# A change to a kernel

A Trainium2 kernel in raw Bass. Each change is traced through the code before it is run; then its result is given, and at the end why.

## The inputs

From the reference program:

~~~python
D_MODEL = 1024
BATCH = 1
SEQ = 256
DEPTH = 1
DA_HEADS = 4
DA_HEAD_DIM = 64
DA_WIDTH = DA_HEADS * 2 * DA_HEAD_DIM
SB_HEADS = 8
SB_HEAD_DIM = 64
SB_WIDTH = SB_HEADS * SB_HEAD_DIM
ROPE_THETA = 10000.0
Q_BLOCK = 128
IN_SIZES = (DA_WIDTH, DA_WIDTH, DA_WIDTH, SB_WIDTH, SB_WIDTH, SB_WIDTH, D_MODEL, D_MODEL)
IN_WIDTH = 3 * DA_WIDTH + 3 * SB_WIDTH + 2 * D_MODEL
N_EXPERTS = 32
TOP_K = 4
D_FF = D_MODEL
SWIGLU_LIMIT = 7.0
SWIGLU_ALPHA = 1.702
MOE_BLOCK = 256
NORM_EPS = 1e-5
kernel_name = "hybrid_diffattn_stickbreak_moe"
_drawn_inputs = setup_inputs
def setup_inputs(seed: int = 0) -> dict:
    key = jax.random.key(seed)
    ks = jax.random.split(key, 24)
    f32 = jnp.float32
    L, D, E, F = DEPTH, D_MODEL, N_EXPERTS, D_FF
    def nrm(k, shape, scale):
        return jax.random.normal(k, shape, f32) * scale
    return {
        "x": nrm(ks[0], (BATCH, SEQ, D), 1.0),
        "norm_mix_g": 1.0 + nrm(ks[1], (L, D), 0.01),
        "w_in": nrm(ks[2], (L, D, IN_WIDTH), D ** -0.5),
        "lambda_q1": nrm(ks[3], (L, DA_HEAD_DIM), 0.1),
        "lambda_k1": nrm(ks[4], (L, DA_HEAD_DIM), 0.1),
        "lambda_q2": nrm(ks[5], (L, DA_HEAD_DIM), 0.1),
        "lambda_k2": nrm(ks[6], (L, DA_HEAD_DIM), 0.1),
        "da_subln_g": 1.0 + nrm(ks[7], (L, 2 * DA_HEAD_DIM), 0.01),
        "w_da_out": nrm(ks[8], (L, DA_WIDTH, D), DA_WIDTH ** -0.5),
        "w_sb_out": nrm(ks[9], (L, SB_WIDTH, D), SB_WIDTH ** -0.5),
        "w_o": nrm(ks[10], (L, D, D), D ** -0.5),
        "norm_ffn_g": 1.0 + nrm(ks[11], (L, D), 0.01),
        "w_router": nrm(ks[12], (L, D, E), D ** -0.5),
        "b_router": nrm(ks[13], (L, E), 0.01),
        "w_gate": nrm(ks[14], (L, E, D, F), D ** -0.5),
        "b_gate": nrm(ks[15], (L, E, F), 0.01),
        "w_up": nrm(ks[16], (L, E, D, F), D ** -0.5),
        "b_up": nrm(ks[17], (L, E, F), 0.01),
        "w_down": nrm(ks[18], (L, E, F, D), F ** -0.5),
        "b_down": nrm(ks[19], (L, E, D), 0.01),
        "norm_final_g": 1.0 + nrm(ks[20], (D,), 0.01),
    }
def setup_inputs(seed=0):
    import zlib
    import numpy as np
    out = dict(_drawn_inputs(seed))
    spreads = {}
    factors = {'lambda_q2': 25.781,
     'da_subln_g': 3.667,
     'b_gate': 21.592,
     'b_up': 31.649,
     'b_down': 51.857,
     'norm_final_g': 200.0,
     'norm_ffn_g': 3.603,
     'b_router': 2.703}
    for name, (base, spread) in spreads.items():
        noise = np.random.default_rng([zlib.crc32(name.encode()), seed]).standard_normal(out[name].shape)
        drawn = base * np.exp(spread * noise) if base else spread * noise
        out[name] = __import__('jax').numpy.asarray(drawn.astype(out[name].dtype))
    for name, factor in factors.items():
        out[name] = (out[name] * factor).astype(out[name].dtype)
    return out
~~~

## The kernel

This version passes the check below. Parts that the changes do not touch are left out, as marked.

~~~python
from contextlib import ExitStack
import numpy as np
import concourse.bass as bass
import concourse.mybir as mybir
from concourse.alu_op_type import AluOpType as ALU
F32 = mybir.dt.float32
BF16 = mybir.dt.bfloat16
I32 = mybir.dt.int32
ACT = mybir.ActivationFunctionType
AX = mybir.AxisListType
P = 128
T = 256
NT = T // P
D = 1024
KC = D // P
HD = 64
HEADS = 8
DA_HEADS = 4
W512 = 512
E = 32
# ... lines 21 to 24 left out
PAIRS = E // 2
PAIRS_PER_ITER = 2
# ... lines 27 to 33 stand in the diff
ROWS2 = 2 * D
FIRST_COLS = T + W512
# ... lines 36 to 41 left out
Q_SCALE = HD ** -0.5
# ... lines 43 to 55 left out
    for at in (1, T + 2):
# ... lines 57 to 67 left out
class Steps:
    def __init__(self, engine, semaphore, base=0):
        self.engine, self.semaphore, self.base, self.n = engine, semaphore, base, 0
    def step(self, instruction):
        instruction.then_inc(self.semaphore, 1)
        self.n += 1
    def settle(self):
# ... lines 75 to 86 stand in the diff
HALVED = 5
def build(nc, x_d, first_d, lam_q1, lam_k1, lam_q2, lam_k2, subln_g, norm_ffn_g, w_router, b_router, b_gate, b_up,
          b_down4, norm_final_g, head_d, experts_d, const_d, out_d):
    ctx = ExitStack()
    with ctx:
        def sb(name, cols, dt=F32):
            return ctx.enter_context(nc.sbuf_tensor(name, [P, cols], dt))
        def sem(name):
            return ctx.enter_context(nc.semaphore(name))
        ring = sb("ring", SLOTS_AT_ALL * SLOT_COLS)
        def whole(s):
            at = SLOT_OF.index(s)
            return ring[:, at * SLOT_COLS:(at + 1) * SLOT_COLS]
        def unit(m):
            return ring[:, 2 * m * SLOT_COLS:2 * (m + 1) * SLOT_COLS]
        def slot(s, rows, cols):
            return whole(s).rearrange("p (c n) -> p c n", c=rows)
# ... lines 104 to 145 left out
        hT = r_a1[:, :].rearrange("p (c t) -> p c t", c=KC)
        mixT = hT
        spare = whole(0)
        b_sum3, b_sum2, b_sum4 = (spare[:, k * D:(k + 1) * D].rearrange("p (c n) -> p c n", c=4) for k in range(3))
# ... lines 150 to 157 stand in the diff
        sga = r_a2[:, :].rearrange("p (c t) -> p c t", c=KC)
        hTr = [r[:, :].rearrange("p (c t) -> p c t", c=KC) for r in (xT_r, g_r)]
        xT = xT_r[:, :].rearrange("p (c s) -> p c s", c=KC)
        kbT = r_kv[:, 0:1024].rearrange("p (c t) -> p c t", c=4)
        vb3 = r_kv[:, 1024:2048].rearrange("p (a n) -> p a n", a=NT)
        gfin = whole(SLOT_OF[0])[:, 0:D]
        xg = whole(SLOT_OF[0])[:, D:2 * D]
        qaT = r_qa[:, 1024:2048].rearrange("p (c t) -> p c t", c=4)
        sgb = r_qa[:, :].rearrange("p (c t) -> p c t", c=KC)
        braw = r_ob[:, 0:2 * BQ].rearrange("p (w n) -> p w n", w=2)
        bpart = [r[:, lo:lo + BQ].bitcast(BF16).rearrange("p (w n) -> p w n", w=2)
# ... lines 169 to 174 stand in the diff
        aT = r_w[:, 4 * BLOCKS:8 * BLOCKS].rearrange("p (h n) -> p h n", h=4)
        pb = r_w[:, 0:HEADS * BLOCKS].rearrange("p (h n) -> p h n", h=HEADS)
# ... lines 177 to 210 left out
        left = carve(r_va, W512 + 72, NT * (E + 4)).rearrange("p (a e) -> p a e", a=NT)
# ... lines 212 to 216 left out
        sq_junk = r_va[:, 0:W512].bitcast(BF16)
        ones_row = sb("ones_row", 2)[:, :]
# ... lines 219 to 224 stand in the diff
        slot_loaded = [sem(f"slot_loaded{s}") for s in range(SLOTS_AT_ALL)]
        unit_loaded = [sem(f"unit_loaded{m}") for m in range(UNITS)]
        third_even = sem("third_even")
        ld_first, last_rows = [sem(f"ld_first{c}") for c in range(KC)], sem("last_rows")
        load_used = sem("load_used")
        early_rows, first_rows_used = sem("early_rows"), sem("first_rows_used")
        early_half = [sem(f"early_half{p}") for p in range(HALVED)]
# ... lines 232 to 234 left out
        ld_bd4, ld_gfin, ld_bias, ld_bias3 = sem("ld_bd4"), sem("ld_gfin"), sem("ld_bias"), sem("ld_bias3")
        ld_gffn = sem("ld_gffn")
        stored = sem("stored")
        const_cast, zeroed = sem("const_cast"), sem("zeroed")
        dve_own, act_own = sem("dve_own"), sem("act_own")
        rstd_ready = sem("rstd_ready")
        squared, summed, sum_spread, rooted, hg_ready, h_ready = (sem(n) for n in (
# ... lines 242 to 250 stand in the diff
        da_s, da_read, da_nm, da_e, da_w = sem("da_s"), sem("da_read"), sem("da_nm"), sem("da_e"), sem("da_w")
        da_t, da_wt, da_o, da_ssq = sem("da_t"), sem("da_wt"), sem("da_o"), sem("da_ssq")
        da_var, da_std, on_ready, tro, oT_act, oT_dve = (sem(n) for n in (
            "da_var", "da_std", "on_ready", "tro", "oT_act", "oT_dve"))
        yb_done, ya_done, mix_ready, wo_done, x1 = (sem(n) for n in ("yb_done", "ya_done", "mix_ready", "wo_done", "x1"))
        tx_done, hTr_dve, hTr_act, rt_done = (sem(n) for n in ("tx_done", "hTr_dve", "hTr_act", "rt_done"))
# ... lines 257 to 272 left out
        head_v = head_d.rearrange("(u p) n -> u p n", p=P)
        experts_v = experts_d.rearrange("(u p) n -> u p n", p=P)
        def rounds_after_first(engine, body, before=None, resume=None):
# ... lines 276 to 288 left out
        def _(sp_):
# ... lines 290 to 305 left out
            def later_loads():
                sp_.dma_start(br[:, :], b_router[0].partition_broadcast(P)).then_inc(ld_router, 16)
                sp_.dma_start(wr3, w_router.rearrange("(c p) e -> p c e", c=KC)).then_inc(ld_router, 16)
                sp_.wait_ge(bias_parts, 5)
                for k in range(3):
                    for q in range(P // E):
# ... lines 312 to 318 stand in the diff
                    for a in range(NT):
# ... lines 320 to 332 stand in the diff
                sp_.dma_start(whole(SLOT_OF[p]), experts_v[row][:, cols]
                              ).then_inc(unit_loaded[m] if odd else slot_loaded[SLOT_OF[p]], 16)
            def load_columns(row, p, lo, hi, loaded):
                at = (p % 2) * SLOT_COLS
                sp_.dma_start(whole(SLOT_OF[p])[:, lo:hi], experts_v[row][:, at + lo:at + hi]).then_inc(loaded, 16)
# ... lines 338 to 346 left out
            def load_iteration(i, it, opening=False, closing=False):
                for q in range(PAIRS_PER_ITER):
# ... lines 349 to 351 left out
                    for m in range(UNITS):
# ... lines 353 to 362 left out
                        for p in (2 * m, 2 * m + 1):
                            if i is None and p < HALVED:
                                sp_.wait_ge(first_rows_used, p + 1)
                                load_columns(row, p, 0, SLOT_COLS // 2, early_half[p])
                                sp_.wait_ge(load_used, n * LOADS_PER_PAIR + p + 1)
# ... lines 368 to 370 left out
                            sp_.wait_ge(load_used, n * LOADS_PER_PAIR + p + 1)
                            if n == PAIRS - 1 and p == LOADS_PER_PAIR - 1:
# ... lines 373 to 381 stand in the diff
                if SLOT_OF[p] == 10:
                    load_columns(UNITS - 1, LOADS_PER_PAIR - 1, SLOT_COLS // 2, SLOT_COLS, early_rows)
            sp_.wait_ge(*slot_free[SLOT_OF[LOADS_PER_PAIR - 1]])
            load_columns(UNITS - 1, LOADS_PER_PAIR - 1, 0, SLOT_COLS // 2, unit_loaded[UNITS - 1])
            sp_.wait_ge(rt_done, 2)
            sp_.dma_start(bd4, b_down4).then_inc(ld_bd4, 16)
# ... lines 388 to 402 left out
        def _(pool):
# ... lines 404 to 415 left out
            for k in (1, 2):
                own.settle()
                own.step(nc.gpsimd.tensor_tensor(braw, braw, bpart[k - 1], ALU.subtract))
# ... lines 419 to 434 stand in the diff
                pool.wait_ge(y_added, half + 1)
                nc.gpsimd.tensor_tensor(xg[:, cols], x3[:, 0, cols], gfin[:, cols], ALU.mult).then_inc(fin_g, 1)
        @block.scalar
        def _(act):
# ... lines 439 to 450 left out
            nc.scalar.activation(roots, bank(0)[:, 0:T], ACT.Sqrt, scale=1.0 / D, bias=eps).then_inc(rooted, 1)
            act.wait_ge(lam_dot, 2)
            nc.scalar.activation(lam4[:, 2:4], lam4[:, 0:2], ACT.Exp).then_inc(lam_exp, 1)
            def wait_step(i):
                act.wait_ge(step_done, i + 1)
            def pair_banks(i):
# ... lines 457 to 468 stand in the diff
                z = bank(4, 4).rearrange("p (h n) -> p h n", h=4)
                nc.scalar.activation(left_over[:, :, 1:T + 1], z[:, :, 0:T], ACT.Sigmoid, scale=-1.0)
                nc.scalar.activation(left_over[:, :, T + 2:SEG], z[:, :, T:BLOCKS], ACT.Sigmoid,
                                     scale=-1.0).then_inc(sb_f, 1)
                nc.scalar.activation(zb, z[:, :, 0:BLOCKS], ACT.Sigmoid).then_inc(sb_beta, 1)
            def stick_turned(g):
                act.wait_ge(sb_t, g + 1)
                nc.scalar.copy(aT, bank(4, 4).rearrange("p (h n) -> p h n", h=4)[:, :, 0:BLOCKS]).then_inc(sb_aT, 1)
            def stick_out(g):
                act.wait_ge(sb_o, g + 1)
# ... lines 479 to 496 stand in the diff
                    nc.scalar.activation(pb[:, h, 0:T], pb[:, h, 0:T], ACT.Exp, bias=nmx[:, h, 0:1],
                                         accum_out=den[:, h, 0:1])
# ... lines 499 to 505 stand in the diff
                for hd, a in ((hd, a) for hd in heads for a in range(NT)):
                    c0 = (hd % 2) * T + a * P
                    junk = 2 * (hd % 2) + a
                    last = nc.scalar.activation(r_tb[:, junk * P:(junk + 1) * P], bank(6 + hd // 2)[:, c0:c0 + P],
                                                ACT.Square,
                                                accum_out=ossq[:, 2 * hd + a:2 * hd + a + 1])
# ... lines 512 to 519 stand in the diff
                nc.scalar.copy(wT[:, hd % 2, :], bank(4 + hd % 2)[:, 0:BLOCKS]).then_inc(da_wt, 1)
            head_squares((0, 1))
            act.wait_ge(da_ssq, 1)
# ... lines 523 to 528 stand in the diff
            def router_input(a, b):
# ... lines 530 to 598 left out
        def _(dve):
# ... lines 600 to 643 left out
            def wait_step(i):
                dve.wait_ge(step_done, i + 1)
            def pair_banks(i):
                return ps[:, (i % 2) * 2 * W512:((i % 2) * 2 + 2) * W512]
            wait_step(QB)
# ... lines 649 to 723 stand in the diff
                    s = bank(4 + (h + 1) % 4)
# ... lines 725 to 733 left out
            def diff_weights(heads):
                for hd in heads:
                    h1, h2 = 2 * hd, 2 * hd + 1
                    dve.wait_ge(da_e, h2 + 1)
                    own.step(nc.vector.reciprocal(rden[:, h1:h2 + 1, :], den[:, h1:h2 + 1, :]))
                    own.settle()
                    own.step(nc.vector.tensor_scalar(c2[:, hd, :], rden[:, h2, :], lamv[:, 1:2], None, ALU.mult))
                    own.settle()
                    spans = ((0, T), (T, BLOCKS))
                    for a, (lo, hi) in enumerate(spans):
                        own.step(nc.vector.tensor_scalar(pb[:, h2, lo:hi], pb[:, h2, lo:hi], c2[:, hd, a:a + 1], None,
                                                         ALU.mult))
                    own.settle()
                    for a, (lo, hi) in enumerate(spans):
                        last = nc.vector.scalar_tensor_tensor(out=pb[:, h1, lo:hi], in0=pb[:, h1, lo:hi],
# ... lines 749 to 759 stand in the diff
            own.step(nc.vector.reciprocal(orstd, ossq))
            own.settle()
            for hd in range(DA_HEADS):
                for a in range(NT):
                    c0 = (hd % 2) * T + a * P
                    last = nc.vector.tensor_scalar(on3[:, a, hd * P:(hd + 1) * P], bank(6 + hd // 2)[:, c0:c0 + P],
                                                   orstd[:, 2 * hd + a:2 * hd + a + 1], None, ALU.mult)
            last.then_inc(on_ready, 1)
# ... lines 768 to 774 stand in the diff
                                                 r_qa[:, b * W512:(b + 1) * W512], ALU.mult))
            for b in range(4):
                dve.wait_ge(ya_done, b + 1)
# ... lines 778 to 974 left out
            for a in range(NT):
# ... lines 976 to 980 left out
                for half in range(2):
                    cols = slice(half * W512, (half + 1) * W512)
                    nc.vector.scalar_tensor_tensor(out=x3[:, a, cols], in0=x3[:, a, cols], scalar=rstd[:, a:a + 1],
                                                   in1=gfin[:, cols], op0=ALU.mult, op1=ALU.mult).then_inc(fin_done, 1)
        @block.tensor
# ... lines 986 to 1039 stand in the diff
                mm(bank(0)[:, 0:T], ones, sums[0], start=True, stop=True).then_inc(sum_spread, 1)
            def project_first():
# ... lines 1042 to 1049 left out
            def stick_scores(g):
                for hh in (0, 2):
                    pair = [(2 * g + hh // 2, slice(j * HD, (j + 1) * HD), bank(4 + hh + j)) for j in range(2)]
                    for c, rows, z in pair:
                        mm(z[:, 0:T], qbT[rows, c, 0:P], kbT[rows, c, :], start=True, stop=True)
                    for c, rows, z in pair:
                        mm(z[:, T:BLOCKS], qbT[rows, c, P:T], kbT[rows, c, P:T], start=True, stop=True).then_inc(sb_z, 1)
            def stick_turn(g):
                if g == 0:
                    pe.wait_ge(ld_id, 16)
                pe.wait_ge(sb_a, g + 1)
                for hh in range(4):
                    for k in range(3):
                        last = nc.tensor.transpose(bank(4 + hh)[:, k * P:(k + 1) * P], zb[:, hh, k * P:(k + 1) * P], ident)
# ... lines 1064 to 1069 stand in the diff
                    for j, h, o in pair:
                        mm(o, vb3[:, 1, h * HD:(h + 1) * HD], aT[:, j, P:BLOCKS], start=True, stop=False)
                    for j, h, o in pair:
                        last = mm(o[:, 0:P], vb3[:, 0, h * HD:(h + 1) * HD], aT[:, j, 0:P], start=False, stop=True)
                last.then_inc(sb_o, 1)
            pe.wait_ge(zeroed, 1)
# ... lines 1076 to 1095 stand in the diff
                if g == 0:
                    pe.wait_ge(sb_ev, 2)
                else:
                    pe.wait_ge(da_read, 4)
                heads = [(slice(h * (HD // 2), (h + 1) * (HD // 2)), bank(4 + (4 * g + h + 1) % 4)) for h in range(4)]
                for keys, cols, queries in ((slice(0, T), slice(0, T), slice(0, P)),
                                            (slice(P, T), slice(T, BLOCKS), slice(P, T))):
                    for w in range(2):
                        for rows, s in heads:
                            last = mm(s[:, cols], qaT[rows, 2 * g + w, queries], kaT[rows, 2 * g + w, keys],
# ... lines 1106 to 1113 stand in the diff
                    pe.wait_ge(da_wt, hd - 1)
                else:
                    pe.wait_ge(da_read, HEADS)
# ... lines 1117 to 1120 left out
            def first_weights():
                transpose_weights(0)
                transpose_weights(1)
            def head_values(hd):
                pe.wait_ge(da_wt, hd + 1)
                o = bank(6 + hd // 2)[:, (hd % 2) * T:(hd % 2 + 1) * T]
                w = wT[:, hd % 2, :]
                v = va3[:, :, hd * P:(hd + 1) * P]
# ... lines 1129 to 1136 stand in the diff
            transpose_weights(3)
# ... lines 1138 to 1145 stand in the diff
                    for a in range(NT):
                        c0 = (hd % 2) * T + a * P
                        last = nc.tensor.transpose(bank(4 + hd // 2)[:, c0:c0 + P], on3[:, a, hd * P:(hd + 1) * P],
# ... lines 1149 to 1155 stand in the diff
                                  heads[:, c, :], start=c == 0, stop=c == 3)
                    if j % 2:
# ... lines 1158 to 1167 left out
            def router_transposes(a, halves):
                for b in halves:
                    for c in range(4):
                        lo = (4 * b + c) * P
# ... lines 1172 to 1178 left out
            def router_transposes_quarter(k):
                pe.wait_ge(x1, 3 + k)
                for c in (2 * k, 2 * k + 1):
                    last = nc.tensor.transpose(bank(7)[:, c * P:(c + 1) * P], x3[:, 1, W512 + c * P:W512 + (c + 1) * P],
# ... lines 1183 to 1189 stand in the diff
                    last = mm(bank(half), mixT[:, j, 0:P], out_weights(j, half), start=j == 0, stop=j == KC - 1)
            last.then_inc(wo_done, 1)
# ... lines 1192 to 1273 left out
            def expert_iteration(i, it, opening=False, closing=False):
                for q in range(PAIRS_PER_ITER):
# ... lines 1276 to 1278 left out
                    def loaded(m):
                        s = SLOT_OF[m]
                        if opening and q == 1 and m < HALVED:
                            pe.wait_ge(early_half[m], 16)
# ... lines 1283 to 1289 stand in the diff
                        else:
                            if m == 0:
# ... lines 1292 to 1403 left out
    for n, step in enumerate(STEP_OF_SLOT):
        c0 = STEP_COLS[step]
        if step in (QA, KA):
# ... lines 1407 to 1411 left out
    for half in range(2):
# ... lines 1413 to 1454 left out
~~~

## The check

Each version is built for the chip and then run in the instruction-level simulator with its race detector on. The run must end, and the outputs must be finite and agree with the reference within bounds. A version can fail by a data race, a semaphore race, a deadlock, NaN or inf, wrong values, a read of memory that it has not written, or a refusal by the build. The simulator fills memory that was never written with NaN and refuses most reads of bytes that still belong to an earlier tile. The race detector takes semaphore waits and drains, with what follows from them, as order. Queue order serves between TensorE's matmuls and transposes, except in the row-tile case below; on another engine it does not order a compute instruction's write after an earlier compute instruction's read, whatever the distance. It also counts as data races, when nothing orders them, two engines on one PSUM bank and 32-partition quadrant, reads included; two matmuls from different row tiles of one tiling mode into one bank and quadrant; and two Pool instructions in which different Q7 cores both read or both write the same 16 partitions, the cores being counted from each operand's start partition. A wait on an engine's compute instruction covers its earlier compute instructions. Most reads of SBUF or PSUM bytes last written under another tensor's name are refused, padding included.

## Change 1, to the kernel above

~~~diff
--- before.py
+++ after.py
@@ -27,7 +27,6 @@
 ITERS = PAIRS // PAIRS_PER_ITER
 SLOTS_AT_ALL = 12
 SLOT_COLS = 4096
-HEAD_RING = 8
 HEAD_LOADS = 14
 LOADS_PER_PAIR = 12
 LOADS_PER_ITER = PAIRS_PER_ITER * LOADS_PER_PAIR
@@ -75,12 +74,19 @@
         self.engine.wait_ge(self.semaphore, self.base + self.n)
 QB, KB, VB, QA, KA, VA, GA0, GA1, GB0, GB1 = range(10)
 STEP_OF_SLOT = [QB, KB, VB, QA, KA, VA, GA0, GA1, GB0, GB1]
-STEP_SLOT = {QB: 0, KB: 1, VB: 2, QA: 3, KA: 4, VA: 5, GA0: 6, GA1: 7, GB0: 8, GB1: 9}
+HEAD_SLOT = {1: 1, 2: 2, 3: 3, 4: 4, 5: 5, 6: 6, 7: 7, 8: 1, 9: 2, 10: 3, 11: 5, 12: 4, 13: 6}
+HEAD_BEFORE = {8: KB, 9: VB, 10: QA, 11: VA, 12: KA, 13: GA0}
+HEAD_ORDER = (1, 2, 3, 5, 6, 7, 4, 8, 9, 10, 12, 11, 13)
+SEVEN = [VB, QA, KA, VA, GA0, GA1, GB0, GB1]
+def head_turn(n):
+    return 2 if n in HEAD_BEFORE else 1
+def seven_banks(k):
+    return 0, 3 if k % 2 else 1, 2
 STEP_COLS = {QA: 0, KA: 512, VA: 1024, QB: 1536, KB: 2048, VB: 2560, GA0: 3072, GA1: 3584, GB0: 4096, GB1: 4608}
 DVE_STEPS_PER_ITER = 6
 SC_PER_PAIR = 4
 SC_AHEAD = SC_PER_PAIR - 1
-SLOT_OF = [6, 7, 0, 8, 1, 9, 2, 3, 10, 4, 5, 11]
+SLOT_OF = [7, 1, 8, 0, 2, 9, 3, 5, 10, 4, 6, 11]
 assert sorted(SLOT_OF) == list(range(SLOTS_AT_ALL))
 UNITS = LOADS_PER_PAIR // 2
 START_FILL = 8
@@ -150,8 +156,9 @@
         a_sum1, a_sum2 = (spare[:, 3 * D + k * W512:3 * D + (k + 1) * W512].rearrange("p (c t) -> p c t", c=4)
                           for k in range(2))
         a_sum3, a_sum4 = (r_o[:, k * W512:(k + 1) * W512].rearrange("p (c t) -> p c t", c=4) for k in range(2))
-        def blocks_of(w):
-            return [[w[:, 4 * i:4 * i + 4, j * T:(j + 1) * T] for j in range(2)] for i in range(2)]
+        def blocks_of(i):
+            w = slot(HEAD_SLOT[i], KC, W512)
+            return [[w[:, 4 * a:4 * a + 4, b * T:(b + 1) * T] for b in range(2)] for a in range(2)]
         g_s = o_s = g_r[:, :]
         u_s = sg_s = r_va[:, :]
         qbT = r_a2[:, 0:1024].rearrange("p (c t) -> p c t", c=4)
@@ -169,6 +176,12 @@
                  for r, lo in ((r_tb, 0), (r_wt, 0), (r_wt, BQ))]
         kaT = r_ka[:, :].rearrange("p (c t) -> p c t", c=4)
         va3 = r_va[:, :].rearrange("p (a n) -> p a n", a=NT)
+        step_out = {VB: vb3, VA: va3, QA: qaT, KA: kaT, GA0: sga[:, 0:4, :], GA1: sga[:, 4:8, :], GB0: sgb[:, 0:4, :],
+                    GB1: sgb[:, 4:8, :]}
+        def result(i, tokens, features):
+            if i in (VB, VA):
+                return step_out[i][:, tokens, features * T:(features + 1) * T].rearrange("p (f t) -> p f t", f=2)
+            return step_out[i][:, 2 * features:2 * features + 2, tokens * P:(tokens + 1) * P]
         hTm = r_va[:, :].rearrange("p (c s) -> p c s", c=KC)
         zb = r_w[:, 0:4 * BLOCKS].rearrange("p (h n) -> p h n", h=4)
         left_over = r_w[:, 4 * BLOCKS:4 * (BLOCKS + SEG)].rearrange("p (h n) -> p h n", h=4)
@@ -219,6 +232,8 @@
         ps = ctx.enter_context(nc.psum_tensor("ps", [P, 8 * W512], F32))
         def bank(b, n=1):
             return ps[:, b * W512:(b + n) * W512]
+        def seven_bank(k, g):
+            return bank(seven_banks(k)[g])[:, 0:T].rearrange("p (f t) -> p f t", f=2)
         def pair_bank(q):
             return 2 * (q % 2)
         Y_B = 4
@@ -242,9 +257,10 @@
             "squared", "summed", "sum_spread", "rooted", "hg_ready", "h_ready"))
         lam_dot, lam_exp = sem("lam_dot"), sem("lam_exp")
         step_done = sem("step_done")
-        a_sums, b_sums, seven_done, seven_first, seven_read = (sem(n) for n in (
-            "a_sums", "b_sums", "seven_done", "seven_first", "seven_read"))
-        evac = [sem(f"evac{i}") for i in range(10)]
+        a_sums, b_sums, seven_done, seven_first, seven_read, seven_left = (sem(n) for n in (
+            "a_sums", "b_sums", "seven_done", "seven_first", "seven_read", "seven_left"))
+        evac = [sem(f"evac{i}") for i in (QB, KB)]
+        gate_ready = sem("gate_ready")
         rope_done = sem("rope_done")
         sb_z, sb_gap, sb_f, sb_beta, sb_a, sb_t, sb_aT, sb_o, sb_ev = (sem(n) for n in (
             "sb_z", "sb_gap", "sb_f", "sb_beta", "sb_a", "sb_t", "sb_aT", "sb_o", "sb_ev"))
@@ -312,7 +328,7 @@
                         sp_.dma_start(bias3[k * E:(k + 1) * E, :, q * BQ:(q + 1) * BQ],
                                       bpart[k][q:P:P // E, :, :]).then_inc(ld_bias3, 16)
             load_first()
-            for n in (1, 2, 3, 5, 6, 7, 4, 9, 10, 11, 12, 8, 13):
+            for n in HEAD_ORDER:
                 if n == 2:
                     small_loads()
                 if n == 7:
@@ -320,13 +336,11 @@
                         sp_.dma_start(x3[:, a, :], x_d[a * P:(a + 1) * P, :]).then_inc(ld_x[a], 16)
                 if n == 4:
                     sp_.wait_ge(step_done, QB + 1)
-                if n == HEAD_RING + 1:
+                if n == 8:
                     later_loads()
-                if n == HEAD_RING:
-                    sp_.wait_ge(step_done, VA + 1)
-                if n > HEAD_RING:
-                    sp_.wait_ge(step_done, STEP_OF_SLOT[n - HEAD_RING] + 1)
-                sp_.dma_start(whole(n % HEAD_RING), head_v[n - 1]).then_inc(slot_loaded[n % HEAD_RING], 16)
+                if n in HEAD_BEFORE:
+                    sp_.wait_ge(step_done, HEAD_BEFORE[n] + 1)
+                sp_.dma_start(whole(HEAD_SLOT[n]), head_v[n - 1]).then_inc(slot_loaded[HEAD_SLOT[n]], 16)
             def load_half(row, p):
                 m, odd = divmod(p, 2)
                 cols = slice(odd * SLOT_COLS, (odd + 1) * SLOT_COLS)
@@ -373,9 +387,9 @@
                                 load_last(row)
                             else:
                                 load_half(row, p)
-            slot_free = {6: (step_done, GA0 + 1), 7: (step_done, GA1 + 1), 8: (da_read, HEADS), 9: (tro, 1),
-                         0: (step_done, GB0 + 1), 1: (step_done, GB1 + 1), 2: (yb_done, 4), 3: (ya_done, 4),
-                         10: (mix_ready, 4), 4: (wo_done, 2), 5: (wo_done, 4), 11: (wo_done, 4)}
+            slot_free = {7: (step_done, GA1 + 1), 1: (step_done, GB0 + 1), 8: (da_read, HEADS), 0: (step_done, GB1 + 1),
+                         2: (step_done, GB1 + 1), 9: (tro, 1), 3: (yb_done, 4), 5: (ya_done, 4),
+                         10: (mix_ready, 4), 4: (wo_done, 2), 6: (wo_done, 4), 11: (wo_done, 4)}
             for p in range(LOADS_PER_PAIR - 1):
                 sp_.wait_ge(*slot_free[SLOT_OF[p]])
                 load_half(p // 2, p)
@@ -419,16 +433,6 @@
                 own.settle()
                 own.step(nc.gpsimd.tensor_copy(bpart[k], braw))
             assert own.n == 5
-            pool.wait_ge(step_done, VB + 1)
-            pool.wait_ge(slot_loaded[STEP_SLOT[VA]], 16)
-            (b11, b12), (b21, b22) = blocks_of(slot(STEP_SLOT[VA], KC, W512))
-            nc.gpsimd.tensor_tensor(b_sum3, b22, b12, ALU.subtract).then_inc(b_sums, 1)
-            pool.wait_ge(b_sums, 5)
-            nc.gpsimd.tensor_tensor(b12, b12, b11, ALU.subtract).then_inc(b_sums, 1)
-            pool.wait_ge(b_sums, 6)
-            nc.gpsimd.tensor_tensor(b_sum2, b22, b12, ALU.subtract).then_inc(b_sums, 1)
-            pool.wait_ge(b_sums, 7)
-            nc.gpsimd.tensor_tensor(b_sum4, b21, b_sum2, ALU.subtract).then_inc(b_sums, 1)
             pool.wait_ge(ld_gfin, 16)
             for half in range(2):
                 cols = slice(half * W512, (half + 1) * W512)
@@ -457,12 +461,14 @@
                 return ps[:, (i % 2) * 2 * W512:((i % 2) * 2 + 2) * W512]
             wait_step(KB)
             nc.scalar.copy(r_kv[:, 0:1024], pair_banks(KB)).then_inc(evac[KB], 1)
-            def seven_copies(k, i, dst, g1):
+            def seven_first_copy(k):
                 act.wait_ge(seven_done, 6 * k + 1)
-                nc.scalar.copy(dst[:, 1, 0:T], bank(g1)[:, 0:T]).then_inc(seven_first, 1)
+                nc.scalar.copy(result(SEVEN[k], 1, 0), seven_bank(k, 0)).then_inc(seven_first, 1)
+            def seven_copies(k):
+                seven_first_copy(k)
                 act.wait_ge(seven_done, 6 * k + 3)
-                nc.scalar.copy(dst[:, 0, 0:T], bank(g1)[:, 0:T]).then_inc(evac[i], 1)
-            seven_copies(0, VB, vb3, 0)
+                nc.scalar.copy(result(SEVEN[k], 0, 0), seven_bank(k, 0)).then_inc(seven_left, 1)
+            seven_copies(0)
             def stick_shares(g):
                 act.wait_ge(sb_z, 4 * (g + 1))
                 act.wait_ge(sb_gap, g + 1)
@@ -479,18 +485,23 @@
                 act.wait_ge(bias_parts, 5)
                 nc.scalar.copy(obT[:, 2 * g:2 * g + 2, :], bank(4).rearrange("p (c t) -> p c t", c=2)).then_inc(sb_ev, 1)
             stick_shares(0)
+            seven_copies(1)
             stick_turned(0)
+            seven_copies(2)
             stick_out(0)
-            seven_copies(1, VA, va3, 2)
+            seven_copies(3)
             stick_shares(1)
-            def sigmoid_of(i, dst, half):
-                wait_step(i)
-                nc.scalar.activation(dst[:, 4 * half:4 * half + 4, :], pair_banks(i).rearrange("p (c t) -> p c t", c=4),
-                                     ACT.Sigmoid).then_inc(evac[i], 1)
-            sigmoid_of(GA0, sga, 0)
+            def sigmoid_of(i):
+                act.wait_ge(seven_left, SEVEN.index(i) + 1)
+                act.wait_ge(seven_read, 5 * SEVEN.index(i) + 5)
+                nc.scalar.activation(step_out[i], step_out[i], ACT.Sigmoid).then_inc(gate_ready, 1)
+            seven_copies(4)
+            seven_copies(5)
+            sigmoid_of(GA0)
             stick_turned(1)
-            sigmoid_of(GA1, sga, 1)
             stick_out(1)
+            seven_copies(6)
+            sigmoid_of(GA1)
             def diff_exp(heads):
                 for h in heads:
                     act.wait_ge(da_nm, h + 1)
@@ -499,7 +510,7 @@
                     nc.scalar.activation(pb[:, h, T:BLOCKS], pb[:, h, T:BLOCKS], ACT.Exp, bias=nmx[:, h, 1:2],
                                          accum_out=den[:, h, 1:2]).then_inc(da_e, 1)
             diff_exp(range(0, 4))
-            sigmoid_of(GB0, sgb, 0)
+            seven_copies(7)
             diff_exp(range(4, 8))
             def head_squares(heads):
                 act.wait_ge(da_o, heads[-1] + 1)
@@ -512,8 +523,6 @@
                 last.then_inc(da_ssq, 1)
             act.wait_ge(ld_bias3, 16 * 12)
             for hd in range(DA_HEADS):
-                if hd == 2:
-                    sigmoid_of(GB1, sgb, 1)
                 act.wait_ge(da_t, hd + 1)
                 if hd >= 2:
                     act.wait_ge(da_o, hd - 1)
@@ -523,6 +532,8 @@
             head_squares((2, 3))
             act.wait_ge(da_var, 1)
             nc.scalar.activation(ossq, ossq, ACT.Sqrt).then_inc(da_std, 1)
+            sigmoid_of(GB0)
+            sigmoid_of(GB1)
             act.wait_ge(tro, 1)
             nc.scalar.activation(oT[:, 0:2, :], bank(4).rearrange("p (c t) -> p c t", c=2), ACT.Copy,
                                  scale=g_sub8).then_inc(oT_act, 1)
@@ -649,75 +660,138 @@
             nc.vector.scalar_tensor_tensor(out=qbT, in0=bank(4, 4).rearrange("p (j n) -> p j n", j=4)[:, :, 0:T],
                                            scalar=Q_SCALE, in1=inv_rms.unsqueeze(1).to_broadcast([P, 4, T]),
                                            op0=ALU.mult, op1=ALU.mult).then_inc(evac[QB], 1)
-            dve.wait_ge(slot_loaded[STEP_SLOT[VB]], 16)
-            (b11, b12), (b21, b22) = blocks_of(slot(STEP_SLOT[VB], KC, W512))
-            nc.vector.tensor_tensor(b_sum3, b22, b12, ALU.subtract).then_inc(b_sums, 1)
-            dve.wait_ge(b_sums, 1)
-            nc.vector.tensor_tensor(b12, b12, b11, ALU.subtract).then_inc(b_sums, 1)
-            dve.wait_ge(b_sums, 2)
-            nc.vector.tensor_tensor(b_sum2, b22, b12, ALU.subtract).then_inc(b_sums, 1)
-            dve.wait_ge(b_sums, 3)
-            nc.vector.tensor_tensor(b_sum4, b21, b_sum2, ALU.subtract).then_inc(b_sums, 1)
-            def seven_adds(k, i, dst, g2, g3):
-                left, right = slice(0, T), slice(T, 2 * T)
+            def block_sums(k):
+                i = SEVEN[k]
+                (b11, b12), (b21, b22) = blocks_of(i)
+                dve.wait_ge(slot_loaded[HEAD_SLOT[i]], 16 * head_turn(i))
+                nc.vector.tensor_tensor(b12, b12, b11, ALU.subtract).then_inc(b_sums, 1)
+                if k:
+                    dve.wait_ge(seven_done, 6 * k - 4)
+                dve.wait_ge(b_sums, 4 * k + 1)
+                nc.vector.tensor_tensor(b_sum2, b22, b12, ALU.subtract).then_inc(b_sums, 1)
+            def later_sums(k):
+                (b11, b12), (b21, b22) = blocks_of(SEVEN[k])
+                if k:
+                    dve.wait_ge(seven_done, 6 * k)
+                dve.wait_ge(b_sums, 4 * k + 2)
+                nc.vector.tensor_tensor(b_sum3, b_sum2, b11, ALU.subtract).then_inc(b_sums, 1)
+                nc.vector.tensor_tensor(b_sum4, b21, b_sum2, ALU.subtract).then_inc(b_sums, 1)
+            def add_second(k):
+                i = SEVEN[k]
                 dve.wait_ge(seven_first, k + 1)
-                for at, b, onto, into in ((2, g2, dst[:, 1, left], dst[:, 0, right]),
-                                          (4, g2, dst[:, 1, left], dst[:, 1, right]),
-                                          (5, g3, dst[:, 1, right], dst[:, 1, right]),
-                                          (6, g2, dst[:, 1, left], dst[:, 1, left]),
-                                          (7, g3, dst[:, 0, right], dst[:, 0, right])):
-                    if at < 7:
-                        dve.wait_ge(seven_done, 6 * k + at)
-                    else:
-                        wait_step(i)
-                    if at == 5:
-                        dve.wait_ge(seven_read, 5 * k + 2)
-                    nc.vector.tensor_tensor(into, bank(b)[:, 0:T], onto, ALU.add).then_inc(seven_read, 1)
-                dve.wait_ge(seven_read, 5 * k + 5)
-                nc.vector.engine_nop().then_inc(evac[i], 1)
-            seven_adds(0, VB, vb3, 1, 2)
+                dve.wait_ge(seven_done, 6 * k + 2)
+                nc.vector.tensor_tensor(result(i, 0, 1), seven_bank(k, 1), result(i, 1, 0), ALU.add).then_inc(seven_read, 1)
+            def add_fourth(k):
+                i = SEVEN[k]
+                dve.wait_ge(seven_done, 6 * k + 4)
+                nc.vector.tensor_tensor(result(i, 1, 1), seven_bank(k, 1), result(i, 1, 0), ALU.add).then_inc(seven_read, 1)
+            def add_fifth(k):
+                i = SEVEN[k]
+                dve.wait_ge(seven_done, 6 * k + 5)
+                dve.wait_ge(seven_read, 5 * k + 2)
+                nc.vector.tensor_tensor(result(i, 1, 1), seven_bank(k, 2), result(i, 1, 1), ALU.add).then_inc(seven_read, 1)
+            def add_sixth(k):
+                i = SEVEN[k]
+                dve.wait_ge(seven_done, 6 * k + 6)
+                nc.vector.tensor_tensor(result(i, 1, 0), seven_bank(k, 1), result(i, 1, 0), ALU.add).then_inc(seven_read, 1)
+            def add_last(k):
+                i = SEVEN[k]
+                wait_step(i)
+                nc.vector.tensor_tensor(result(i, 0, 1), seven_bank(k, 2), result(i, 0, 1), ALU.add).then_inc(seven_read, 1)
+            block_sums(0)
+            later_sums(0)
+            add_second(0)
+            block_sums(1)
+            add_fourth(0)
+            add_fifth(0)
+            add_sixth(0)
+            later_sums(1)
+            add_last(0)
             dve.wait_ge(ld_const, 16 * 3)
             dve.wait_ge(const_cast, 1)
-            def stick_weights(g):
+            def stick_gaps(g):
                 if g:
                     dve.wait_ge(sb_o, g)
                 own.settle()
                 nc.vector.memset(left_over[:, :, 0:1], 0.0)
                 nc.vector.memset(left_over[:, :, T + 1:T + 2], 0.0).then_inc(sb_gap, 1)
+            def stick_scan(g, heads):
                 dve.wait_ge(sb_gap, g + 1)
                 dve.wait_ge(sb_f, g + 1)
-                for hh in range(4):
+                for hh in heads:
                     own.step(nc.vector.tensor_tensor_scan(left_over[:, hh, 1:SEG], left_over[:, hh, 1:SEG],
                                                           seed[:, 1:SEG], 0.0, ALU.mult, ALU.add))
+            def stick_weights(g):
                 own.settle()
                 dve.wait_ge(sb_beta, g + 1)
                 nc.vector.tensor_tensor(zb[:, :, 0:T], zb[:, :, 0:T], left_over[:, :, 0:T], ALU.mult)
                 nc.vector.tensor_tensor(zb[:, :, T:BLOCKS], zb[:, :, T:BLOCKS], left_over[:, :, T + 1:SEG - 1],
                                         ALU.mult).then_inc(sb_a, 1)
-            def rotate(i, dst, scale):
-                wait_step(i)
-                x4 = pair_banks(i).rearrange("p (g w t) -> p g w t", g=2, w=2)
+            def rotate(i, scale):
+                dst = step_out[i]
+                dve.wait_ge(seven_left, SEVEN.index(i) + 1)
+                dve.wait_ge(seven_read, 5 * SEVEN.index(i) + 5)
+                x4 = dst.rearrange("p (g w) t -> p g w t", g=2)
                 turned = r_tb.rearrange("p (g w t) -> p g w t", g=2, w=2)
                 cos, sin = rope_t[:, 0:T], rope_t[:, T:2 * T]
                 own.settle()
-                nc.vector.scalar_tensor_tensor(out=dst, in0=pair_banks(i).rearrange("p (c t) -> p c t", c=4),
-                                               scalar=scale, in1=cos.unsqueeze(1).to_broadcast([P, 4, T]),
-                                               op0=ALU.mult, op1=ALU.mult)
                 for w in range(2):
-                    last = nc.vector.scalar_tensor_tensor(out=turned[:, :, w, :], in0=x4[:, :, 1 - w, :],
-                                                          scalar=(-scale, scale)[w],
-                                                          in1=sin.unsqueeze(1).to_broadcast([P, 2, T]), op0=ALU.mult,
-                                                          op1=ALU.mult)
-                last.then_inc(evac[i], 1)
-                dve.wait_ge(evac[i], 1)
+                    own.step(nc.vector.scalar_tensor_tensor(out=turned[:, :, w, :], in0=x4[:, :, 1 - w, :],
+                                                            scalar=(-scale, scale)[w],
+                                                            in1=sin.unsqueeze(1).to_broadcast([P, 2, T]), op0=ALU.mult,
+                                                            op1=ALU.mult))
+                own.settle()
+                own.step(nc.vector.scalar_tensor_tensor(out=dst, in0=dst, scalar=scale,
+                                                        in1=cos.unsqueeze(1).to_broadcast([P, 4, T]), op0=ALU.mult,
+                                                        op1=ALU.mult))
+                own.settle()
                 own.step(nc.vector.tensor_tensor(dst, dst, r_tb.rearrange("p (c t) -> p c t", c=4), ALU.add))
                 nc.vector.engine_nop().then_inc(rope_done, 1)
+            stick_gaps(0)
+            add_second(1)
+            stick_scan(0, range(4))
+            add_fourth(1)
+            add_fifth(1)
             stick_weights(0)
+            block_sums(2)
+            add_sixth(1)
+            add_last(1)
+            later_sums(2)
+            add_second(2)
+            block_sums(3)
+            add_fourth(2)
+            add_fifth(2)
+            add_sixth(2)
+            later_sums(3)
+            add_last(2)
             dve.wait_ge(ld_bias3, 16 * 12)
-            rotate(QA, qaT, Q_SCALE)
-            rotate(KA, kaT, 1.0)
-            seven_adds(1, VA, va3, 3, 0)
+            rotate(QA, Q_SCALE)
+            add_second(3)
+            block_sums(4)
+            add_fourth(3)
+            add_fifth(3)
+            stick_gaps(1)
+            add_sixth(3)
+            later_sums(4)
+            add_last(3)
+            rotate(KA, 1.0)
+            add_second(4)
+            block_sums(5)
+            add_fourth(4)
+            add_fifth(4)
+            stick_scan(1, range(2))
+            add_sixth(4)
+            later_sums(5)
+            add_last(4)
+            stick_scan(1, range(2, 4))
+            add_second(5)
             stick_weights(1)
+            add_fourth(5)
+            add_fifth(5)
+            block_sums(6)
+            add_sixth(5)
+            later_sums(6)
+            add_last(5)
             def diff_max(heads):
                 for h in heads:
                     dve.wait_ge(da_s, h + 1)
@@ -749,11 +823,24 @@
                                                               scalar=rden[:, h1, a:a + 1], in1=pb[:, h2, lo:hi],
                                                               op0=ALU.mult, op1=ALU.add)
                     last.then_inc(da_w, 1)
-            dve.wait_ge(sb_o, 2)
+            add_second(6)
             diff_max(range(0, 4))
-            diff_weights((0, 1))
+            add_fourth(6)
+            block_sums(7)
+            add_fifth(6)
+            diff_weights((0,))
+            add_sixth(6)
+            later_sums(7)
+            add_last(6)
             diff_max(range(4, 8))
-            diff_weights((2, 3))
+            add_second(7)
+            diff_weights((1,))
+            add_fourth(7)
+            diff_weights((2,))
+            add_fifth(7)
+            add_sixth(7)
+            diff_weights((3,))
+            add_last(7)
             dve.wait_ge(da_ssq, 2)
             nc.vector.tensor_scalar(ossq, ossq, 1.0 / P, NORM_EPS, ALU.mult, ALU.add).then_inc(da_var, 1)
             dve.wait_ge(da_std, 1)
@@ -768,7 +855,7 @@
             dve.wait_ge(tro, 1)
             nc.vector.tensor_scalar(oT[:, 2:4, :], bank(5).rearrange("p (c t) -> p c t", c=2), g_sub8, None,
                                     ALU.mult).then_inc(oT_dve, 1)
-            dve.wait_ge(evac[GB1], 1)
+            dve.wait_ge(gate_ready, 4)
             for b in range(4):
                 dve.wait_ge(yb_done, b + 1)
                 own.step(nc.vector.tensor_tensor(r_qa[:, b * W512:(b + 1) * W512], bank(b),
@@ -986,54 +1073,58 @@
         def _(pe):
             mm = nc.tensor.matmul
             def wait_slot(n):
-                pe.wait_ge(slot_loaded[n % HEAD_RING], 16 * (n // HEAD_RING + (1 if n % HEAD_RING else 0)))
-            def project(i, halfway=None):
-                n = STEP_SLOT[i]
-                wait_slot(n)
-                if i in (QA, GA0):
-                    pe.wait_ge(evac[i - 1], 2)
-                if i >= 2:
-                    pe.wait_ge(evac[i - 2], 2 if i - 2 in (VB, VA) else 1)
-                w = slot(n % HEAD_RING, KC, W512)
-                b = (i % 2) * 2
+                pe.wait_ge(slot_loaded[HEAD_SLOT[n]], 16 * head_turn(n))
+            def project_keys():
+                wait_slot(KB)
+                w = slot(HEAD_SLOT[KB], KC, W512)
                 for j in range(4):
-                    if halfway and j == 2:
-                        halfway()
                     for c in range(KC):
-                        if i == KB and j == 0 and c % 4 == 0:
+                        if j == 0 and c % 4 == 0:
                             pe.wait_ge(h_ready, c // 4 + 1)
-                        wj, h = w[:, c, j * P:(j + 1) * P], hT[:, c, :]
-                        last = mm(bank(b + j // 2)[:, (j % 2) * T:(j % 2 + 1) * T], wj, h, start=c == 0,
-                                  stop=c == KC - 1)
+                        last = mm(bank(2 + j // 2)[:, (j % 2) * T:(j % 2 + 1) * T], w[:, c, j * P:(j + 1) * P],
+                                  hT[:, c, :], start=c == 0, stop=c == KC - 1)
                 last.then_inc(step_done, 1)
-            def project_by_seven(k, i):
-                n = STEP_SLOT[i]
-                wait_slot(n)
-                g1, g2, g3 = (bank(b)[:, 0:T] for b in ((0, 1, 2), (2, 3, 0))[k])
-                (b11, b_sum1), (b21, b22) = blocks_of(slot(n, KC, W512))
+            def project(k, after_first=None, after_fourth=None, after_sixth=None):
+                i = SEVEN[k]
+                wait_slot(i)
+                (b11, b_sum1), (b21, b22) = blocks_of(i)
                 a11, a12, a21, a22 = (hT[:, 4 * c:4 * c + 4, a * P:(a + 1) * P] for a in range(NT) for c in range(2))
-                def product(out, a, b, start):
-                    for c in range(4):
-                        last = mm(out, a[:, c, :], b[:, c, :], start=start and c == 0, stop=c == 3,
-                                  skip_group_check=True)
+                def product(g, a, b, start):
+                    if i in (VB, VA):
+                        for c in range(4):
+                            last = mm(seven_bank(k, g).rearrange("p f t -> p (f t)"), a[:, c, :], b[:, c, :],
+                                      start=start and c == 0, stop=c == 3, skip_group_check=True)
+                        return last
+                    for f in range(2):
+                        for c in range(4):
+                            last = mm(seven_bank(k, g)[:, f, :], b[:, c, f * P:(f + 1) * P], a[:, c, :],
+                                      start=start and f == 0 and c == 0, stop=c == 3, skip_group_check=True)
                     return last
                 if k:
-                    pe.wait_ge(evac[i - 2], 1)
-                product(g1, a11, b11, True).then_inc(seven_done, 1)
+                    pe.wait_ge(seven_left, k)
+                product(0, a11, b11, True).then_inc(seven_done, 1)
                 pe.wait_ge(a_sums, 1)
+                pe.wait_ge(b_sums, 4 * k + 2)
+                product(1, a_sum2, b_sum2, True).then_inc(seven_done, 1)
+                if after_first:
+                    after_first()
+                pe.wait_ge(seven_first, k + 1)
+                product(0, a12, b21, False).then_inc(seven_done, 1)
+                pe.wait_ge(seven_read, 5 * k + 1)
                 pe.wait_ge(b_sums, 4 * k + 3)
-                product(g2, a_sum2, b_sum2, True).then_inc(seven_done, 1)
-                pe.wait_ge(seven_first, k + 1)
-                product(g1, a12, b21, False).then_inc(seven_done, 1)
-                pe.wait_ge(seven_read, 5 * k + 1)
-                product(g2, a_sum3, b_sum3, False).then_inc(seven_done, 1)
-                pe.wait_ge(evac[i - 1], 1)
-                product(g3, a_sum1, b_sum1, True).then_inc(seven_done, 1)
+                product(1, a_sum3, b_sum3, False).then_inc(seven_done, 1)
+                if after_fourth:
+                    after_fourth()
+                if k == 0:
+                    pe.wait_ge(evac[KB], 1)
+                product(2, a_sum1, b_sum1, True).then_inc(seven_done, 1)
                 pe.wait_ge(seven_read, 5 * k + 2)
                 pe.wait_ge(b_sums, 4 * k + 4)
-                product(g2, a22, b_sum4, False).then_inc(seven_done, 1)
+                product(1, a22, b_sum4, False).then_inc(seven_done, 1)
+                if after_sixth:
+                    after_sixth()
                 pe.wait_ge(seven_read, 5 * k + 3)
-                product(g3, a_sum4, b22, False).then_inc(step_done, 1)
+                product(2, a_sum4, b22, False).then_inc(step_done, 1)
             def spread_sum():
                 pe.wait_ge(zeroed, 1)
                 pe.wait_ge(summed, 1)
@@ -1064,6 +1155,8 @@
                 last.then_inc(sb_t, 1)
             def stick_values(g):
                 pe.wait_ge(sb_aT, g + 1)
+                pe.wait_ge(seven_left, 1)
+                pe.wait_ge(seven_read, 5)
                 for hh in (0, 2):
                     pair = [(j, 4 * g + j, bank(4)[j % 2 * HD:(j % 2 + 1) * HD, (j // 2) * T:(j // 2 + 1) * T])
                             for j in (hh, hh + 1)]
@@ -1076,20 +1169,19 @@
             for _ in range(START_FILL):
                 mm(bank(1)[:, 0:P], ones, ones, start=True, stop=True)
             project_first()
-            project(KB)
-            project_by_seven(0, VB)
-            pe.wait_ge(evac[KB], 1)
+            project_keys()
+            project(0)
             stick_scores(0)
-            project(QA)
+            project(1)
             stick_turn(0)
-            project(KA)
+            project(2)
             stick_values(0)
-            project_by_seven(1, VA)
-            pe.wait_ge(sb_ev, 1)
-            stick_scores(1)
-            project(GA0)
-            stick_turn(1)
-            project(GA1)
+            def second_scores():
+                pe.wait_ge(sb_ev, 1)
+                stick_scores(1)
+            project(3, after_fourth=second_scores)
+            project(4)
+            project(5, after_fourth=lambda: stick_turn(1))
             stick_values(1)
             pe.wait_ge(rope_done, 2)
             def diff_scores(g):
@@ -1106,8 +1198,7 @@
                                       start=w == 0, stop=w == 1)
                             if cols.start and w == 1:
                                 last.then_inc(da_s, 1)
-            project(GB0, halfway=lambda: diff_scores(0))
-            diff_scores(1)
+            project(6, after_first=lambda: diff_scores(0), after_sixth=lambda: diff_scores(1))
             def transpose_weights(hd):
                 pe.wait_ge(da_w, hd + 1)
                 if hd >= 2:
@@ -1129,8 +1220,9 @@
                 mm(o[:, 0:P], w[:, 0:P], v[:, 0], start=True, stop=False)
                 mm(o[:, 0:P], w[:, P:T], v[:, 1], start=False, stop=True)
                 mm(o[:, P:T], w[:, T:BLOCKS], v[:, 1], start=True, stop=True).then_inc(da_o, 1)
-            project(GB1, halfway=first_weights)
-            pe.wait_ge(evac[VA], 2)
+            project(7, after_fourth=first_weights)
+            pe.wait_ge(seven_left, 4)
+            pe.wait_ge(seven_read, 20)
             head_values(0)
             transpose_weights(2)
             head_values(1)
@@ -1138,8 +1230,8 @@
             head_values(2)
             head_values(3)
             wait_slot(10)
-            pe.wait_ge(evac[GB0], 1)
-            pe.wait_ge(evac[GB1], 1)
+            pe.wait_ge(seven_left, 8)
+            pe.wait_ge(seven_read, 40)
             def transpose_outputs():
                 pe.wait_ge(on_ready, 1)
                 for hd in range(DA_HEADS):
@@ -1149,7 +1241,7 @@
                                                    ident)
                 last.then_inc(tro, 1)
             def project_out(n, first_bank, heads, done):
-                w = slot(n % HEAD_RING, 4, D)
+                w = slot(HEAD_SLOT[n], 4, D)
                 for j in range(KC):
                     for c in range(4):
                         last = mm(bank(first_bank + j // 2)[:, (j % 2) * T:(j % 2 + 1) * T], w[:, c, j * P:(j + 1) * P],
@@ -1183,7 +1275,7 @@
                                                ident)
                 last.then_inc(tx_done, 1)
             def out_weights(j, half):
-                return slot((12 + half) % HEAD_RING, KC, W512)[:, j, :]
+                return slot(HEAD_SLOT[12 + half], KC, W512)[:, j, :]
             for j in range(KC):
                 pe.wait_ge(mix_ready, j // 2 + 1)
                 for half in range(2):
@@ -1283,7 +1375,7 @@
                         if first_pair and m == LOADS_PER_PAIR - 1:
                             pe.wait_ge(early_rows, 16)
                         if m % 2 == 0 and (opening or closing):
-                            before = len(range(s or HEAD_RING, HEAD_LOADS, HEAD_RING)) if s < HEAD_RING else 0
+                            before = list(HEAD_SLOT.values()).count(s)
                             pe.wait_ge(slot_loaded[s], (before + (1 if opening else 3) + q) * 16)
                         elif last_pair and m == LOADS_PER_PAIR - 1:
                             pe.wait_ge(last_rows, 16)
~~~

### Trace

1. The hunks, in order.
- `HEAD_RING` goes; `HEAD_SLOT`, `HEAD_BEFORE`, `HEAD_ORDER`, `SEVEN` and `seven_banks` (banks 0, 1 or 3, 2) come; `SLOT_OF` is permuted.
- `blocks_of(i)` takes a step; `result` views `vb3`, `va3`, `qaT`, `kaT`, `sga`, `sgb`.
- `seven_bank`; new semaphores `seven_left`, `gate_ready`; `evac` keeps QB and KB.
- SP: load order, waits, `slot_free`.
- Pool: the VA block sums go, with their waits on `step_done`, `slot_loaded`, `b_sums`.
- ACT: `seven_copies(0..7)`; sigmoids work in place in SBUF.
- DVE: `block_sums`, `later_sums`, five adds per k; the stick code is split; `rotate` works in SBUF; `dve.wait_ge(sb_o, 2)` goes.
- PE: `project(k)` for eight steps, with hooks; `before` is recounted.

2. Counts per k: `seven_done` +6, `seven_read` +5, `b_sums` +4, `seven_first` and `seven_left` +1. `step_done` runs QB 1, KB 2, then k gives k+3, which equals i+1 since SEVEN[k] = k+2. Final waits `seven_left` 8 and `seven_read` 40 match.

3. Slots. Load n goes to `HEAD_SLOT[n]`: 8→1 (after KB), 9→2 (VB), 10→3 (QA), 11→5 (VA), 12→4 (KA), 13→6 (GA0). Each `HEAD_BEFORE` names the slot's first user. DVE reads of that slot end at `b_sums` 4k+4, awaited by PE before product 6, so `step_done` covers them. `head_turn` gives 32 for the second load, and `before` is 2 for slots 1 to 6, 1 for slot 7, 0 for slot 0. Slot 0 holds `b_sum2..4`, last read in `project(7)`; `slot_free[0]` is `step_done` 10. `SLOT_OF[0]` = 7 frees at GA1+1. The slot accounting holds.

4. Algebra. With S1 = b12−b11 and b_sum2 = b22−S1, the new `b_sum3` = b_sum2−b11 = b22−b12, the old value. The start flag for transposed steps is `start and f == 0 and c == 0`. The Trainium skill (PSUM — Partial Sum Buffer) states that the flag clears the bits of the whole bank and that a group on disjoint columns then overwrites, so f = 1 starts clean. `result` gives [P,2,128] in both forms; each add has one PSUM input.

5. `b_sum` reuse. `b_sum2` for k is written after `seven_done` 6k−4 = 6(k−1)+2, the PE read of the last one. The DVE reads of it in `later_sums(k−1)` are the other hazard. k=1: `add_second(0)` waits only `seven_done` 2, but `block_sums(1)` waits `b_sums` ≥ 5, the increment of its own first subtraction, which covers the earlier DVE instructions. `later_sums(k)` waits `seven_done` 6k, past both readers of `b_sum3` and `b_sum4`.

6. Bank 0 (g=0). Product 1 waits `seven_left` k, product 3 waits `seven_first` k+1. At k=0, bank 0 was read by ACT's `Sqrt` on `bank(0)[:, 0:T]`; `project_keys` waits `h_ready`, whose producer is left out.

7. Banks 1 and 3 (g=1). Product 2 of k starts the bank last read by `add_sixth(k−2)`, count 5(k−2)+4. PE waited `seven_read` 5(k−1)+1 in `project(k−1)`, which is larger. For k=1, bank 3 was read by the KB copy, and `evac[KB]` was awaited in `project(0)`. Product 4 waits 5k+1 (`add_second`), product 6 waits 5k+2 (`add_fourth`).

8. Bank 2 (g=2). Product 5 of k overwrites what `add_last(k−1)` read, count 5k. PE holds 5k+1 from the wait before product 4. Product 7 waits 5k+3, the `add_fifth` read. Covered for k = 0 to 7.

9. `result` accesses. Does `add_sixth`, writing (1,0), follow the reads in `add_second` and `add_fourth`? `add_fifth` waits `seven_read` 5k+2 earlier on the queue. `add_last` reads (0,1) from `add_second`, covered by the same wait. ACT wrote (1,0) before `seven_first`.

10. Aliases: `sga` shares `r_a2` with `qbT` (chunks 0:4 are columns 0:1024). GA0 results (k=4) are written after `seven_done` 25; `stick_scores(1)` runs inside `project(3)`, earlier on PE. `sgb` shares `r_qa` with `qaT` (1024:2048): GB0 writes 0:1024, GB1 (k=7) writes over `qaT` after `seven_done` 43, and `diff_scores(1)` is in `project(6)`. `r_tb` in `rotate` follows `ld_bias3`.

11. The removed `dve.wait_ge(sb_o, 2)`: `diff_max` writes `pb` over `aT`. It waits `da_s`, raised by matmuls issued after `stick_values(1)` and after `pe.wait_ge(sb_ev, 2)`. The order survives. In `stick_gaps(1)`, `sb_o` ≥ 1 still guards `left_over`.

12. Banks 4 to 7. `stick_scores(0)` lost `pe.wait_ge(evac[KB], 1)`, but `project(0)` holds it; the `qbT` write precedes `block_sums(0)` on DVE, covered by `b_sums` 2. `stick_turn(g)` waits `sb_a`, behind `sb_beta`. `stick_scores(1)` waits `sb_ev` 1; `stick_out(0)` follows `stick_turned(0)` on ACT.

13. Can the queues lock? Run k=3: PE `second_scores` needs `stick_out(0)`, placed before `seven_copies(3)`. ACT `stick_shares(1)` needs `sb_gap` 2; DVE `stick_gaps(1)` sits after `add_fifth(3)`, needing `seven_done` 23, reachable. `block_sums(2)` waits slot 4, loaded after QB. k=5: `stick_turn(1)` after product 4 needs `stick_weights(1)`, placed after `add_second(5)`; ACT runs `sigmoid_of(GA0)` (`seven_read` 25) and then `stick_turned(1)`. No cycle.

14. k=6: after product 2, `diff_scores(0)` needs `sb_ev` 2; `stick_out(1)` precedes `seven_copies(6)`. DVE `add_second(6)`, then `diff_max(0..3)`. ACT `seven_copies(6)` needs 39, `sigmoid_of(GA1)` 30, `diff_exp` `da_nm`. `block_sums(7)` needs load 9, issued after `step_done` 3. k=7: `first_weights` after product 4 needs `da_w` 2; `diff_weights((1,))` needs `da_e` 4 only. Product 3 needs `seven_first` 8; `seven_copies(7)` precedes `diff_exp(4..8)`, and `diff_weights((2,))` waits `da_e` 6 after `add_fourth(7)`. PE raises 46 before the hook, so all proceed.

15. SP order: load 8 waits `later_loads` (`bias_parts` 5, Pool, no PE dependence printed). Waits run 2, 3, 4, 5, 6, 7, ascending. `ld_bias3` precedes them.

16. Gates: DVE waits `gate_ready` 4, covering all four sigmoids. GB1's in-place sigmoid waits `seven_left` 8 for ACT's own copies. `project_out` into banks 0 to 3 follows `seven_read` 40. Semaphores: `rope_done` rides an `engine_nop` as before and reaches the engine; in `later_sums` the two increments come from one in-order queue. `rotate(KA)` opens with `own.settle()` before rewriting `r_tb`. `kaT` in `r_ka` has no other printed user.

17. Weighing. No printed line gave a race, a cycle or a miscount. The riskiest new access is product 5 overwriting bank 2 after `add_last(k−1)`, closed by `pe.wait_ge(seven_read, 5 * k + 1)`. The remaining risk is accuracy: the seven-product form now feeds queries, keys and gates in fp32, a small added rounding. Aliases in left-out lines cannot be checked. The version is expected to pass.

Verdict before the run: it passes the check (chance of passing: 73 in 100).

### Result

The version passed the check. It also gave the right result on a Trainium2 chip.

## Why change 1 passed

A near version failed with a data race:

~~~text
PsumBankConflict: PSUM bank conflict (core 0): Activation READ(ps) and the earlier PE WRITE(ps) both use PSUM bank 0, partitions 0-31, and nothing orders them: the earlier instruction is PE instruction #93 and engine Activation is only synchronized with PE instructions through #85.
Prior Instruction I-2090 :  PE Matmult out=[dt.float32@ps_set+256:[[4096, 128], [1, 256]]] in=[dt.float32@ring_set+18176:[[49152, 128], [1, 256]], dt.float32@ring_set+15744:[[49152, 128], [1, 128]]] start_tensor_calc=False stop_tensor_calc=True tile_size=(128, 128) tile_position=(0, 0)  update:S[seven_done]++1
[cut]
~~~

From that version to this one (the hunks that bear on the fault; 8 others are left out):

~~~diff
--- before.py
+++ after.py
@@ -82,6 +82,5 @@
     return 2 if n in HEAD_BEFORE else 1
 def seven_banks(k):
-    b = 2 * (k % 2)
-    return (b, 0), (b + 1, 0), (b, T)
+    return 0, 3 if k % 2 else 1, 2
 STEP_COLS = {QA: 0, KA: 512, VA: 1024, QB: 1536, KB: 2048, VB: 2560, GA0: 3072, GA1: 3584, GB0: 4096, GB1: 4608}
 DVE_STEPS_PER_ITER = 6
@@ -235,6 +234,5 @@
             return ps[:, b * W512:(b + n) * W512]
         def seven_bank(k, g):
-            b, lo = seven_banks(k)[g]
-            return bank(b)[:, lo:lo + T].rearrange("p (f t) -> p f t", f=2)
+            return bank(seven_banks(k)[g])[:, 0:T].rearrange("p (f t) -> p f t", f=2)
         def pair_bank(q):
             return 2 * (q % 2)
@@ -470,5 +468,5 @@
                 seven_first_copy(k)
                 act.wait_ge(seven_done, 6 * k + 3)
-                nc.scalar.copy(result(SEVEN[k], 0, 0), seven_bank(k, 0)).then_inc(evac[SEVEN[k]], 1)
+                nc.scalar.copy(result(SEVEN[k], 0, 0), seven_bank(k, 0)).then_inc(seven_left, 1)
             seven_copies(0)
             def stick_shares(g):
@@ -1101,10 +1099,8 @@
                         for c in range(4):
                             last = mm(seven_bank(k, g)[:, f, :], b[:, c, f * P:(f + 1) * P], a[:, c, :],
-                                      start=start and c == 0, stop=c == 3, skip_group_check=True)
+                                      start=start and f == 0 and c == 0, stop=c == 3, skip_group_check=True)
                     return last
-                if k == 1:
-                    pe.wait_ge(evac[KB], 1)
-                if k >= 2:
-                    pe.wait_ge(evac[SEVEN[k - 2]], 2)
+                if k:
+                    pe.wait_ge(seven_left, k)
                 product(0, a11, b11, True).then_inc(seven_done, 1)
                 pe.wait_ge(a_sums, 1)
@@ -1120,4 +1116,6 @@
                 if after_fourth:
                     after_fourth()
+                if k == 0:
+                    pe.wait_ge(evac[KB], 1)
                 product(2, a_sum1, b_sum1, True).then_inc(seven_done, 1)
                 pe.wait_ge(seven_read, 5 * k + 2)
~~~

The weakest place is the PSUM layout of the three partial sums in `project(k)`. The message states the rule: two engines on one bank and partitions 0-31 need an order. The Trainium skill (PSUM — Partial Sum Buffer) agrees that disjoint columns of one bank and quadrant still collide.

The near version returned `(b, 0), (b + 1, 0), (b, T)`, so sums 0 and 2 shared bank b. The prior instruction, `ps_set+256` with no start flag, updating `seven_done`, is the last matmul of `product(2, a_sum1, b_sum1, True)` at k = 0, writing columns 256 to 511 of bank 0: of the two products of sum 2 only this one raises `seven_done`, a 256-column output belongs to VB or VA, and VA (k = 3) had b = 2. The ACT read is the second copy in `seven_copies`, which waits only `seven_done` 6k+3 = 3, while that product raises the fifth count; #85 and #93 lie eight apart, two products of four matmuls. No wait orders the two.

The passing line is `return 0, 3 if k % 2 else 1, 2`: ACT's two copies read bank 0, which only products 1 and 3 of a step write. The new bank reuse is guarded by `pe.wait_ge(seven_left, k)` before product 1, by `pe.wait_ge(seven_read, 5 * k + 1)` before bank 2 is restarted, and by `pe.wait_ge(evac[KB], 1)` before product 5 at k = 0, since `project_keys` left the keys in banks 2 and 3.

The trace in hindsight. Steps 6 to 8 decided it: each bank's writers were matched to waits on its readers. Step 8 is false for k = 0 in "Product 5 of k overwrites what `add_last(k−1)` read": no `add_last(−1)` exists; bank 2's earlier reader is ACT's KB copy, covered by `pe.wait_ge(evac[KB], 1)`. Step 5 says that `add_second(0)` waits only `seven_done` 2; it also waits `seven_first` 1, which does not change that step's conclusion. The trace did not name separate banks for sums 0 and 2 as the safeguard. Step 6 (the `h_ready` producer), step 11 (the body of `diff_max`), step 15 (`bias_parts`) and step 16 (`r_ka`) rested partly on left-out lines. The pass settles the doubts on accuracy and hidden aliases.

To carry over. When a change packs several accumulation groups into PSUM and other engines read them part-way, list per bank every TensorE write and every ScalarE or VectorE read, and find a semaphore wait for each pair. Different columns of one bank and quadrant do not separate them.
